# A change to a kernel

A Trainium2 kernel in raw Bass. Each change is traced through the code before it is run; then its result is given, and at the end why.

## The inputs

From the reference program:

~~~python
D_MODEL = 1024
BATCH = 1
SEQ = 512
DEPTH = 2
GRID_W = 64
D_MIX = D_MODEL
ATTN_WIDTH = D_MIX // 2
SSD_WIDTH = D_MIX - ATTN_WIDTH
HEAD_DIM = 64
N_Q_HEADS = ATTN_WIDTH // HEAD_DIM
N_KV_HEADS = 2
KV_WIDTH = N_KV_HEADS * HEAD_DIM
Q_BLOCK = 128
ROPE_THETA = 10000.0
ROPE_AXIS_DIM = HEAD_DIM // 2
SSD_HEAD_DIM = 64
SSD_HEADS = SSD_WIDTH // SSD_HEAD_DIM
SSD_GROUPS = 2
D_STATE = 128
D_CONV = 5
CONV_PAD = D_CONV // 2
CHUNK = 128
CONV_CH = SSD_WIDTH + 2 * SSD_GROUPS * D_STATE
DT_MIN = 0.001
DT_MAX = 0.1
D_IN_PROJ = ATTN_WIDTH + 2 * KV_WIDTH + SSD_WIDTH + CONV_CH + 2 * SSD_HEADS
D_FF = -(-8 * D_MODEL // (3 * 256)) * 256
EPS = 1e-6
DEPTH_2 = 1
HG_HEADS = 8
HG_HEAD_DIM = 128
HG_WIDTH = HG_HEADS * HG_HEAD_DIM
HG_CHUNK = 64
LRU_WIDTH = D_MODEL
LRU_HEADS = 8
LRU_HEAD_DIM = LRU_WIDTH // LRU_HEADS
LRU_CONV = 4
LRU_C = 8.0
CONV_WIDTH = D_MODEL
CONV_KERNEL = 31
N_BRANCH = 3
D_FF_2 = 2816
_first_inputs = second_inputs
_narrow_inputs = second_inputs
def setup_inputs(seed=0):
    out = dict(first_inputs(seed))
    for name, value in second_inputs(seed + 1).items():
        if name != "x":
            out[name + "_2"] = value
    return out
def setup_inputs(seed=0):
    import zlib
    import numpy as np
    out = dict(_drawn_inputs(seed))
    spreads = {}
    factors = {'q_norm_w': 8.0,
     'k_norm_w': 8.0,
     'cv_dw_b_2': 3.15,
     'cv_ln_g_2': 5.155,
     'cv_ln_b_2': 5.108}
    for name, (base, spread) in spreads.items():
        noise = np.random.default_rng([zlib.crc32(name.encode()), seed]).standard_normal(out[name].shape)
        drawn = base * np.exp(spread * noise) if base else spread * noise
        out[name] = __import__('jax').numpy.asarray(drawn.astype(out[name].dtype))
    for name, factor in factors.items():
        out[name] = (out[name] * factor).astype(out[name].dtype)
    return out
~~~

## The kernel

This version passes the check below. Parts that the changes do not touch are left out, as marked.

~~~python
import numpy as np
import concourse.bass as bass
from concourse import mybir
F32 = mybir.dt.float32
F32R = mybir.dt.float32r
U8 = mybir.dt.uint8
ALU = mybir.AluOpType
ACT = mybir.ActivationFunctionType
AX = mybir.AxisListType.X
P = 128
T = 512
D = 1024
# ... lines 13 to 16 left out
RAW = 4
SPL = 4
LOOK = 3
SLOT = 1024
# ... lines 21 to 27 stand in the diff
LAST = len(LEVELS) + 2
TAPS = 31
MIX_PART = {"hf": 1024, "hq": 0, "hg": 3072, "ca": 6144, "cb": 7168}
MIX_ORDER = [(what, j + i) for j in range(0, 6, 2) for group in (("hf",), ("hq",), ("hg",), ("ca", "cb")) for i in range(2) for what in group]
MIX_ORDER += [(what, j) for group in (("hf", "hq", "hg"), ("ca", "cb")) for j in (6, 7) for what in group]
# ... lines 33 to 39 left out
ADD_FFN = (1, 3, 4, 6)
# ... lines 41 to 43 left out
TOKEN_NORM = (0, 2, 6)
GROUP = {
# ... lines 46 to 53 stand in the diff
    **dict.fromkeys(["shi", "sq", "hsq", "rsq", "rosq", "csq", "sv"], "square"),
    **dict.fromkeys(["root", "hroot", "rroot", "roroot", "croot"], "rooted"),
    **dict.fromkeys(["hlo", "flo", "ylo", "yls", "sslo", "tlo", "tlob"], "xlow"),
    **dict.fromkeys(["hhi", "fhi", "yhi", "yhs", "sshi", "thi", "thib"], "xhigh"),
# ... lines 58 to 73 left out
        for part, down in zip(PARTS, DOWN):
# ... lines 75 to 80 left out
        for part, down in zip(PARTS, DOWN):
# ... lines 82 to 112 left out
def columns():
# ... lines 114 to 119 left out
    for name, k in (("fnorm", 8), ("nf1", 8), ("nmix2", 8), ("bin", 88), ("lb", 8), ("hgn", 1), ("lcw", 32),
                    ("lcb", 8), ("lgb", 16), ("lam", 8), ("cvw", 8 * TAPS), ("cvb", 8), ("cvg", 8), ("cvn", 8),
                    ("nf2", 8), ("nfin", 8), ("eps", 1), ("eps5", 1), ("one", 1),
                    ("row0", 1), ("row1", 1)):
        at[name] = n
        n += k
# ... lines 126 to 132 stand in the diff
    "dve_macc dve_cacc dve_max dve_merge dve_mul dve_nrm dve_own dve_pick dve_runb pe_run dve_rf dve_rf0 "
    "dve_rcs dve_root5 dve_rope dve_ry dve_scale dve_stadd dve_tap dve_ulo dve_w dve_w45 dve_xbt dve_xc dve_xd dve_xlow dve_xscale "
    "dve_xtd pool_ya dve_yl dve_yv dve_yz dve_zout pe_cums pe_dec pe_gates pe_lp pe_off pe_ones pe_pv pe_qk pe_prod "
    "pe_ro pe_sc pe_half pe_slot pe_st pe_token pe_turn pe_yb pe_yt act_ytc pool_sac pe_far pe_near dve_up dve_tots dve_warm dve_rolo act_dt act_qhigh dve_qlow "
).split()
TIMES = {
# ... lines 139 to 168 left out
    "up": (("dve", 0.46316),), "pick": (("dve", 0.38827),), "spread": (("act", 0.61122),), "half": (("act", 1.2432),),
    "ry": (("dve", 1.2117),), "ylo": (("dve", 0.6499),), "tap": (("dve", 0.75),), "xbt": (("dve", 1.6509),),
    "ldecay": (("act", 0.59921),), "lclip": (("dve", 1.8772),), "llog": (("act", 0.33339),), "ldiff": (("dve", 1.5808),),
# ... lines 172 to 178 stand in the diff
DELAY = {"v": 0.38043, "zsilu": 0.77358, "pace1": 0.37491, "pace2": 6.0781, "turned": 0.81963, "sums": 0.30369, "ss": 1.401,
         "hsum": 0.075925, "picked": 0.55886, "lru": 5.6906, "sq": 0.27228, "third": 0.17664, "merged": 0.20081, "until": 0.087442}
# ... lines 181 to 183 left out
FUNCTIONS = {
    **dict.fromkeys("root hroot hsq rroot dta ex dexp gsq exp small rln dd eb roroot ldecay llog lmult croot".split(), LOG_EXP),
    **dict.fromkeys("silu zsilu xsilu cvsilu qsilu gsilu".split(), "silu"),
    **dict.fromkeys("fk qsig gsig cbsig gact bsig".split(), "sigmoid"),
# ... lines 188 to 197 stand in the diff
class Order:
    def __init__(self):
        self.slots = plan()
# ... lines 201 to 204 left out
        self.bank, self.after = {}, {}
# ... lines 206 to 208 left out
        self.used = 0
        self.slot_of, self.final, self.low, self.rhs, self.token = {}, {}, {}, {}, {}
        self.first, self.pair_of, self.product_end, self.products = {}, {}, {}, 0
        self.halved = set()
# ... lines 213 to 216 left out
    def add(self, *step):
        group = GROUP.get(step[0], step[0])
        self.count[group] = self.n[step] = self.count.get(group, 0) + 1
        self.steps.append(step)
        t = self.now
        if FUNCTIONS.get(step[0], self.functions) != self.functions:
            self.functions = FUNCTIONS[step[0]]
            self.engine_end["act"] += 1.28
        for engine, us in TIMES.get(step[0], ()):
            t = self.engine_end[engine] = max(t, self.engine_end[engine]) + us
            if engine == "pe":
                self.now = t
            t += HANDOVER
        self.end[step] = t
        return step
# ... lines 232 to 235 left out
        self.bank[key], self.after[key] = b, self.emptied[b]
    def free(self, key, *evictions):
        b = self.bank[key]
        self.held.discard(b)
        self.emptied[b] = list(evictions)
        self.bank_end[b] = max(self.end[step] for _, step in evictions)
# ... lines 242 to 245 left out
    def advance(self, look=LOOK):
        while self.next_split < min(self.next_slot + look, self.used + SPL, len(self.slots)):
            k = self.next_split
            if k - RAW in self.pair_of and not self.summed(self.pair_of[k - RAW]):
                break
# ... lines 251 to 257 stand in the diff
        self.load()
    def slot(self, name, i, r0, c0):
# ... lines 260 to 269 left out
    def spawn(self, chain):
        self.chains.append([self.now, chain])
# ... lines 272 to 303 left out
    def until(self, *steps):
        while any(self.end.get(s, self.now + 1) > self.now for s in steps):
            yield 0.1
    def added(self, *steps):
        while any(s not in self.n for s in steps):
            yield 0.1
# ... lines 310 to 445 left out
        for pair in SEVEN[f]:
# ... lines 447 to 456 left out
        for part, rows in zip(PARTS, DOWN):
# ... lines 458 to 493 left out
    def seven(self, f, gate, up, i, up0, j):
# ... lines 495 to 497 left out
        slots = self.slot(gate, i, 0, j * P), self.slot(up, i, 0, up0 + j * P)
# ... lines 499 to 524 left out
    def combined(self, f):
        yield self.add("sv", f)
        for k in range(4):
            if k < 3:
                done = self.add("ss", f, k)
            else:
                done = self.add("sd", f)
            yield done
            yield self.add("sshi", f, k)
            self.add("sslo", f, k)
# ... lines 535 to 553 stand in the diff
        p = ("out", ADD_FFN[f], j)
        self.rhs[p] = ("F", f)
# ... lines 556 to 565 left out
        for r in PARTS[-1]:
            _, i, nr = self.slot_of[p, r]
# ... lines 568 to 674 left out
    def to_tokens(self, l):
# ... lines 676 to 679 left out
        for i in range(2):
            self.take(("xT", l, i), "side")
            last = self.add("xT", l, i)
# ... lines 683 to 853 left out
    def recurrences(self, *pair):
# ... lines 855 to 859 left out
        for k in range(len(LEVELS) + 1):
            if k > 0:
                for i in pair:
                    up = self.add("up", i, k)
# ... lines 864 to 867 left out
            for i in pair:
                last = self.add("lp", i, k)
# ... lines 870 to 947 left out
    def lru_in(self, j):
# ... lines 949 to 953 left out
        self.spawn(self.lru(j))
        self.product(("lg", j), ("H", 6), "w_in_mix_2", 0, 5120 + j * P)
        self.spawn(self.lru_gate(j))
    def lru_gate(self, j):
# ... lines 958 to 964 stand in the diff
    def lru(self, j):
        if j < 2:
            yield from self.until(("ylo", 7))
# ... lines 968 to 976 left out
        for i in range(2):
            self.take(("gates", j, i), "side")
        yield self.add("gates", j)
        if j > 0:
# ... lines 981 to 987 stand in the diff
        yield self.add("llog", j)
        yield self.add("ldiff", j)
# ... lines 990 to 1053 left out
    def block2(self):
# ... lines 1055 to 1081 left out
            self.free(("hq", j), ("act_qsilu", self.add("qsilu", j)))
        def last_gate(j):
            if j >= 2:
                yield from self.added(("ry", j - 2))
            yield 0.0
            self.free(("hg", j), ("act_gsilu", self.add("gsilu", j)))
        def conv_value(j):
            yield 0.0
            self.free(("ca", j), ("act_ca", self.add("ca", j)))
        taken = {"hf": first_gate, "hq": queries, "hg": last_gate, "ca": conv_value, "cb": self.conv_gate}
        for what, j in MIX_ORDER:
            self.product((what, j), ("H", 6), m, 0, MIX_PART[what] + j * P)
            self.spawn(taken[what](j))
# ... lines 1095 to 1145 left out
        for _ in range(2):
# ... lines 1147 to 1153 left out
def build(nc, xkeep, stream, xin, vecs, consts, masks, limits, rope, hbias, gates, out):
# ... lines 1155 to 1166 left out
    WR = sb("WR", 16, [RAW, SLOT])
# ... lines 1168 to 1172 left out
    MSF = sb("MSF", 164, [len(LEVELS), 64])
# ... lines 1174 to 1197 left out
    TS = sb("TS", 206, [2, 3, T])
    WS = sb("WS", 48, [SPL, SLOT])
# ... lines 1200 to 1202 left out
    RQ = sb("RQ", 0, [4, T])
    ROT = sb("ROT", 148, [2, T])
    COS = sb("COS", 152, [T])
    SIN = sb("SIN", 154, [T])
    Z = sb("Z", 156, [CH, T])
    XBC = sb("XBC", 164, [DT, T])
# ... lines 1209 to 1216 left out
    DTR = sb("DTR", 206.25, [CH, 16])
# ... lines 1218 to 1226 left out
    SD = sb("SD", 130, [7, CH, 16])
# ... lines 1228 to 1243 left out
    GB = sb("GB", 12, [2, T])
    YL = sb("YL", 0, [DT, T])
# ... lines 1246 to 1251 left out
    SGA = sb("SGA", 152, [2, T])
# ... lines 1253 to 1255 left out
    HB = sb("HB", 132, [D])
    CU = sb("CU", 164, [DT, T])
    VH = sb("VH", 180, [CH, D])
    MG = sb("MG", 180, [DT, T])
    SOF = sb("SOF", 204, [768])
    LX = sb("LX", 196, [2, T])
    GG = sb("GG", 200, [2, T])
# ... lines 1263 to 1265 left out
    GI = sb("GI", 78, [T])
# ... lines 1267 to 1271 left out
    PS = [nc.alloc_psum_tensor(f"PS{i}", [P, 512], F32) for i in range(8)]
    IDN, ONES, BONES, TRIF, TRIB, UP, LOW = (CON[:, i, :] for i in range(7))
# ... lines 1274 to 1282 stand in the diff
    PRS = (PR[:, 0, :], PR[:, 1, :], SGB[:, 1, :], RQ[:, 3, :], RQ[:, 0, :])
    NORM_COLUMN = (at["nmix", 0], at["nffn", 0], at["nmix", 1], at["nffn", 1], at["fnorm"], at["nf1"], at["nmix2"], at["nf2"], at["nfin"])
    offset = [0]
    for _, _, _, nr, _, ncol in o.slots:
# ... lines 1287 to 1298 left out
    def slot_tiles(k):
        part = slice(0, o.slots[k][3] * o.slots[k][5])
        return WR[:, k % RAW, part], WHI[:, k % SPL, part], WLO[:, k % SPL, part]
    def weights(k):
        size = o.slots[k][3] * o.slots[k][5]
        hi, lo = WHI[:, k % SPL, 0:size], WLO[:, k % SPL, 0:size]
# ... lines 1305 to 1310 stand in the diff
        b = SEVEN[f].index(j) % 2
        return (x[:, b, :, :].rearrange("p u c -> p (u c)") for x in (TS, THI, TLO))
    def block_weights(f, j, u):
        k_gate, k_up = o.slot_of["seven", f, j]
# ... lines 1315 to 1342 left out
    def halves(l, t):
        src = RQ[:, (2 + t) % 4, :]
# ... lines 1345 to 1359 left out
        def wait_ge(self, sem, value):
            if self.passed.get(id(sem), 0) < value:
                self.passed[id(sem)] = value
                self.engine.wait_ge(sem, value)
# ... lines 1364 to 1387 left out
    def tensor_engine(e):
# ... lines 1389 to 1396 left out
        for _ in range(3):
            e.matmul(PS[7][:, :], WARM[:, 0:P], WARM[:, :], start=True, stop=True)
        for step in o.steps:
# ... lines 1400 to 1438 left out
            elif kind == "srow":
                f, j, u, r = a
                bank, half, fresh = PRODUCTS[u]
                k_gate, k_up = o.slot_of["seven", f, j]
# ... lines 1443 to 1542 left out
            elif kind == "hrow":
                p, r, h = a
                k, i, nr = o.slot_of[p, r]
                out, part = PS[o.bank[*p, h]], HALVES[h]
# ... lines 1547 to 1696 left out
            elif kind == "lp":
# ... lines 1698 to 1706 left out
                if k < len(LEVELS):
                    for c in range(CH):
                        for b in (0, 64):
                            block = slice(c * P + b, c * P + b + 64)
# ... lines 1711 to 1767 left out
    def scalar_engine(e):
        q = Waits(e)
        own = [0]
        def settle(instruction):
            own[0] += 1
            instruction.then_inc(S["act_own"], 1)
            q.wait_ge(S["act_own"], own[0])
# ... lines 1775 to 1780 left out
        for step in o.steps:
# ... lines 1782 to 1786 left out
            if kind == "high":
                k, = a
                raw, hi, lo = slot_tiles(k)
                q.wait_ge(s_w[k % RAW], 16 * (k // RAW + 1))
                if k >= SPL:
                    q.wait_ge(S["pe_slot"], k - SPL + 1)
                if k in o.halved:
                    hi, raw = hi[:, T:2 * T], raw[:, T:2 * T]
                e.copy(hi, raw).then_inc(S["act_high"], 1)
# ... lines 1796 to 1804 left out
            elif kind == "sshi":
                f, k = a
                q.wait_ge(S["dve_scale"], n["ss", f, k] if k < 3 else n["sd", f])
# ... lines 1808 to 1812 left out
            elif kind == "thi":
                f, j = a
                total, hi, _ = sums(f, j)
                q.wait_ge(S["dve_scale"], n["tsum", f, j])
                e.copy(hi, total).then_inc(S["act_xhigh"], 1)
# ... lines 1818 to 1824 stand in the diff
                q.wait_ge(S["pe_prod"], o.product_end[f, j, 2 * k])
                if k == 0 and two_before(f, j) is not None:
                    q.wait_ge(S["dve_gs"], n["ww", f, two_before(f, j)])
                bank = PS[o.bank["seven", f, j, 2 * k]]
                e.copy(bank[:, HALVES[1]] if k else first(f, j), bank[:, HALVES[0]]).then_inc(S["act_uhi"], 1)
            elif kind == "uhi":
# ... lines 1831 to 1834 left out
                e.activation(HHI[:, j, :], X[:, j, :], ACT.Copy, scale=norm_weight(m, j)).then_inc(S["act_uhi"], 1)
# ... lines 1836 to 1852 left out
            elif kind == "root":
# ... lines 1854 to 1856 left out
                total = PS[o.bank["sum", m, 0]][:, :]
# ... lines 1858 to 1952 left out
            elif kind == "qhi":
# ... lines 1954 to 1957 left out
                for src, high, low in halves(l, t):
                    last = e.copy(high, src)
# ... lines 1960 to 2041 left out
            elif kind == "small":
# ... lines 2043 to 2045 left out
                e.activation(SMT[:, 1, :], SMT[:, 1, :], ACT.Exp, scale=-1.0).then_inc(S["act_chain"], 1)
                q.wait_ge(S["dve_chain"], 7)
                e.activation(SMT[:, 3, :], SMT[:, 2, :], ACT.Ln).then_inc(S["act_chain"], 1)
            elif kind == "fk":
                j, = a
                p = j % 2
                if j == 0:
                    q.wait_ge(s_spill, 48)
                if j >= 2:
                    q.wait_ge(S["dve_up"], n["up", j - 2, LAST])
# ... lines 2056 to 2058 left out
                e.activation(KB[:, p, :], PS[o.bank["hf", j]][:, :], ACT.Sigmoid, bias=NEGB[:, j:j + 1], scale=-1.0).then_inc(S["act_fk"], 1)
            elif kind == "qsilu":
# ... lines 2061 to 2064 left out
                e.activation(QB[:, j % 2, :], PS[o.bank["hq", j]][:, :], ACT.Silu, bias=vec("bin", j)).then_inc(S["act_qsilu"], 1)
            elif kind == "ca":
                j, = a
                done(q, ("ca", j))
                e.activation(CU[:, j, :], PS[o.bank["ca", j]][:, :], ACT.Identity, bias=vec("bin", 48 + j)).then_inc(S["act_ca"], 1)
            elif kind == "gsilu":
                j, = a
                done(q, ("hg", j))
                if j >= 2:
                    q.wait_ge(S["dve_ry"], n["ry", j - 2])
                e.activation(GB[:, j % 2, :], PS[o.bank["hg", j]][:, :], ACT.Silu, bias=vec("bin", 24 + j)).then_inc(S["act_gsilu"], 1)
            elif kind == "cbsig":
                j, = a
                done(q, ("cb", j))
                if j >= 2:
                    q.wait_ge(S["dve_cu"], n["cu", j - 2])
                e.activation(SGA[:, j % 2, :], PS[o.bank["cb", j]][:, :], ACT.Sigmoid, bias=vec("bin", 56 + j)).then_inc(S["act_cbsig"], 1)
# ... lines 2082 to 2126 left out
            elif kind == "cv0":
# ... lines 2128 to 2131 left out
                e.activation(CVA[:, j % 2, :], CU[:, j, :], ACT.Identity, bias=vec("cvb", j),
                             scale=vec("cvw", 8 * (TAPS - 1) + j)).then_inc(S["act_cv0"], 1)
# ... lines 2134 to 2137 left out
            elif kind == "lx":
# ... lines 2139 to 2142 left out
                e.activation(LX[:, j % 2, :], PS[o.bank["lx", j]][:, :], ACT.Identity, bias=vec("bin", 32 + j)).then_inc(S["act_lx"], 1)
            elif kind == "gelu":
                j, = a
# ... lines 2146 to 2152 stand in the diff
                if j >= 2:
                    q.wait_ge(S["dve_gi"], n["lclip", j - 2])
                else:
                    q.wait_ge(S["dve_xlow"], n["ylo", 7])
                e.activation(XBS[j % 2][:, :], LX[:, j % 2, :], ACT.Identity, bias=vec("lcb", j), scale=vec("lcw", 24 + j)).then_inc(S["act_xb0"], 1)
            elif kind == "gact":
                j, = a
                q.wait_ge(S["pe_gates"], n["gates", j])
# ... lines 2161 to 2167 stand in the diff
                e.activation(GA[:, :], GR[:, :], ACT.Exp, scale=C8[:, j:j + 1])
            elif kind == "llog":
# ... lines 2170 to 2172 left out
                e.activation(GT[:, :], GT[:, :], ACT.Ln, bias=vec("one"), scale=-1.0).then_inc(S["act_gln"], 1)
            elif kind == "lmult":
                j, = a
                q.wait_ge(S["dve_gd"], n["ldiff", j])
                e.activation(GM[:, :], GM[:, :], ACT.Exp, scale=0.5).then_inc(S["act_gm"], 1)
            elif kind == "bsig":
# ... lines 2179 to 2187 left out
                e.activation(dst, PS[o.bank["bg", x, j]][:, :], ACT.Sigmoid, bias=vec("bin", 64 + 8 * x + j)).then_inc(S["act_bsig"], 1)
            elif kind == "yhs":
                x, j = a
                if x == 1:
                    src = YL[:, j, :]
                    q.wait_ge(S["dve_yl"], n["yl", j])
                    done(q, ("br", 0, 7))
                elif x == 2:
                    src = CU[:, j, :]
                    done(q, ("br", 1, 7))
                    q.wait_ge(S["act_cvsilu"], n["cvsilu", j])
                else:
                    src = MG[:, j, :]
# ... lines 2201 to 2219 left out
    def vector_engine(e):
# ... lines 2221 to 2223 left out
        def settle(instruction):
            own[0] += 1
            instruction.then_inc(S["dve_own"], 1)
            q.wait_ge(S["dve_own"], own[0])
        q.wait_ge(s_head, 16)
        for step in o.steps:
# ... lines 2230 to 2237 left out
            elif kind == "ss":
# ... lines 2239 to 2243 left out
                if k > 0:
                    q.wait_ge(S["dve_scale"], n["ss", f, k - 1])
# ... lines 2246 to 2252 left out
                t.then_inc(S["dve_scale"], 1)
            elif kind == "sd":
                f, = a
                q.wait_ge(S["dve_scale"], n["ss", f, 0])
                e.tensor_tensor(SV[:, :, :], X[:, 0:4, HALVES[1]], X[:, 0:4, HALVES[0]], ALU.subtract).then_inc(S["dve_scale"], 1)
            elif kind == "sslo":
                f, k = a
                q.wait_ge(S["act_xhigh"], n["sshi", f, k])
                e.tensor_tensor(SLO[:, k, :, :].rearrange("p r t -> p (r t)"), combination(f, k),
                                SHI[:, k, :, :].rearrange("p r t -> p (r t)").bitcast(F32), ALU.subtract).then_inc(S["dve_xlow"], 1)
            elif kind == "tsum":
                f, j = a
                k_gate, k_up = o.slot_of["seven", f, j]
                (gate, _, _), (up, _, _) = slot_tiles(k_gate), slot_tiles(k_up)
                for k in (k_gate, k_up):
                    q.wait_ge(s_w[k % RAW], 16 * (k // RAW + 1))
                used = two_before(f, j)
                if used is None:
                    q.wait_ge(S["dve_xlow"], n["sslo", f, 3])
# ... lines 2272 to 2286 stand in the diff
                q.wait_ge(S["act_xhigh"], n["thi", f, j])
                e.tensor_tensor(lo, total, hi.bitcast(F32), ALU.subtract).then_inc(S["dve_xlow"], 1)
            elif kind == "tlob":
                f, j = a
                k = o.slot_of["seven", f, j][1]
                _, hi, lo = slot_tiles(k)
                q.wait_ge(S["act_xhigh"], n["thib", f, j])
                e.tensor_tensor(lo[:, 0:T], WS[:, k % SPL, 0:T], hi[:, 0:T].bitcast(F32), ALU.subtract).then_inc(S["dve_xlow"], 1)
            elif kind == "pd":
                f, j = a
                q.wait_ge(S["act_uhi"], n["snap", f, j, 0])
                q.wait_ge(S["pe_prod"], o.product_end[f, j, 1])
                q.wait_ge(S["dve_xlow"], n["flo", f, j - 2])
                e.tensor_tensor(HF[:, j % 2, HALVES[0]], PS[o.bank["seven", f, j, 1]][:, HALVES[0]], first(f, j), ALU.subtract
                                ).then_inc(S["dve_gs"], 1)
            elif kind == "ww":
                f, j = a
                q.wait_ge(S["pe_prod"], o.product_end[f, j, 5])
                settle(e.tensor_tensor(HF[:, j % 2, HALVES[1]], PS[o.bank["seven", f, j, 1]][:, HALVES[0]], first(f, j), ALU.subtract))
                bank = PS[o.bank["seven", f, j, 0]]
                e.tensor_tensor(bank[:, HALVES[1]], bank[:, HALVES[1]], HF[:, j % 2, HALVES[1]], ALU.subtract).then_inc(S["dve_gs"], 1)
            elif kind == "gs" and a[1] in SEVEN[a[0]]:
# ... lines 2309 to 2313 left out
                e.tensor_tensor(SQ[:, j % 2, :], PS[o.bank["seven", f, j, 0]][:, :], RS[:, :], ALU.mult).then_inc(S["dve_gs"], 1)
# ... lines 2315 to 2318 left out
                e.tensor_tensor(HF[:, j % 2, :], PS[o.bank["seven", f, j, 2]][:, :], HF[:, j % 2, :], ALU.add).then_inc(S["dve_gs"], 1)
# ... lines 2320 to 2330 left out
                settle(e.tensor_tensor(HF[:, 0, :], PS[o.bank["part", f, j]][:, :], RS[:, :], ALU.mult))
# ... lines 2332 to 2373 left out
                e.scalar_tensor_tensor(HF[:, j % 2, :], X[:, j, :], norm_weight(m, j), RS[:, :], ALU.mult, ALU.mult).then_inc(S["dve_scale"], 1)
# ... lines 2375 to 2386 left out
                e.tensor_tensor(HLO[:, j, :], HF[:, j % 2, :], HHI[:, j, :].bitcast(F32), ALU.subtract).then_inc(S["dve_xlow"], 1)
# ... lines 2388 to 2393 left out
                e.tensor_tensor(SQ[:, j % 2, :], PS[o.bank["gate", f, j]][:, :], RS[:, :], ALU.mult).then_inc(S["dve_gs"], 1)
# ... lines 2395 to 2400 left out
                e.tensor_tensor(HF[:, j % 2, :], SQ[:, j % 2, :], PS[o.bank["up", f, j]][:, :], ALU.mult).then_inc(S["dve_mul"], 1)
# ... lines 2402 to 2404 left out
                e.tensor_tensor(FLO[:, j % PART, :], HF[:, j % 2, :], FHI[:, j % PART, :].bitcast(F32), ALU.subtract).then_inc(S["dve_xlow"], 1)
# ... lines 2406 to 2417 left out
            elif kind == "hadd":
                h, = a
                part, p = HALVES[h], ("out", ADD_FFN[-1], DT - 1)
# ... lines 2421 to 2430 left out
            elif kind == "hscale":
                h, j = a
                part = HALVES[h]
                q.wait_ge(S["act_rooted"], n["hroot", h])
                if j == DT - 1:
                    q.wait_ge(S["dve_add"], n["hadd", h])
# ... lines 2437 to 2440 left out
            elif kind == "qns":
                l, = a
                q.wait_ge(s_con, 32)
                settle(e.tensor_scalar(QNS[:, :], col(l, "qn", 0, 2), 0.125, None, ALU.mult))
            elif kind == "conv":
                l, j = a
                q.wait_ge(S["act_conv0"], n["conv0", l, j])
                acc, src = XBC[:, j, :], PS[o.bank["xbc", l, j]]
# ... lines 2449 to 2455 left out
            elif kind == "dt":
# ... lines 2457 to 2460 left out
                    t = e.scalar_tensor_tensor(DTR[:, c, :], DTR[:, c, :], RSC[:, c:c + 1],
                                               col(l, "dtb", 0, 16), ALU.mult, ALU.add)
# ... lines 2463 to 2469 stand in the diff
                    q.wait_ge(S["dve_rope"], n["rope", l, t - 1])
                w = QNS if t else col(l, "kn", 0, 2)
                e.scalar_tensor_tensor(SGB[:, 2, :], RQ[:, (2 + t) % 4, :], w[:, 0:1], COS[:, :], ALU.mult, ALU.mult)
                e.scalar_tensor_tensor(SGB[:, 3, :], ROT[:, t % 2, :], w[:, 1:2], SIN[:, :], ALU.mult, ALU.mult).then_inc(S["dve_rcs"], 1)
# ... lines 2474 to 2480 left out
            elif kind == "qlo":
                l, t = a
                q.wait_ge(S["act_qhigh"], n["qhi", l, t])
                for src, high, low in halves(l, t):
                    last = e.tensor_tensor(low, src, high.bitcast(F32), ALU.subtract)
                last.then_inc(S["dve_qlow"], 1)
# ... lines 2487 to 2490 left out
            elif kind == "dta":
                l, = a
                x0, sd = DTR[:, :, :], [SD[:, i, :, :] for i in range(7)]
                q.wait_ge(S["dve_dt"], n["dt", l])
                settle(e.tensor_scalar(sd[0], x0, -1.0, None, ALU.mult))
                e.tensor_tensor(sd[0], sd[0], x0, ALU.max).then_inc(S["dve_chain"], 1)
                q.wait_ge(S["act_chain"], 3 * l + 1)
                e.tensor_scalar(sd[2], sd[1], 1.0, None, ALU.add).then_inc(S["dve_chain"], 1)
# ... lines 2499 to 2608 left out
            elif kind == "nrm":
                l, u = a
                k = 2 * u % 8
                q.wait_ge(S["act_exp"], n["exp", l, 2 * u + 1])
# ... lines 2613 to 2619 left out
            elif kind == "small":
                s = [SMT[:, i, :] for i in range(4)]
                lg, lam = vec("lb", 0, 8), vec("lam", 0, 8)
                e.tensor_tensor(s[0], lg, lg, ALU.subtract).then_inc(S["dve_chain"], 1)
# ... lines 2624 to 2628 left out
                e.tensor_scalar(NEGB[:, :], vec("bin", 8, 8), -1.0, None, ALU.mult)
# ... lines 2630 to 2637 left out
                settle(e.tensor_tensor(s[3], s[3], s[2], ALU.add))
                settle(e.tensor_scalar(s[0], s[0], 0.0, None, ALU.max))
# ... lines 2640 to 2646 stand in the diff
                done_chunk(q, ("hv", g), c)
                q.wait_ge(S["act_rooted"], n["root", 6])
                e.scalar_tensor_tensor(VH[:, c, 512 * g:512 * g + 512], PS[o.bank["hv", g, c]][:, :], RSC[:, c:c + 1],
                                       HB[:, 512 * g:512 * g + 512], ALU.mult, ALU.add).then_inc(S["dve_hv"], 1)
# ... lines 2651 to 2655 left out
            elif kind == "rf":
                j, = a
                f, k = FB[:, j % 2, :], KB[:, j % 2, :]
                q.wait_ge(S["act_fk"], n["fk", j])
# ... lines 2660 to 2670 left out
            elif kind == "up":
# ... lines 2672 to 2677 left out
                elif k < LAST:
                    h = 2 ** (k - 2)
                    q.wait_ge(S["dve_tots"], n["tots", j])
                    q.wait_ge(S["dve_up"], n["up", j, k - 1])
# ... lines 2682 to 2685 left out
                else:
                    total = totals(j, P)
                    q.wait_ge(S["pe_near"], n["near", j])
                    e.tensor_scalar(qk[:, 3 * P:T], qk[:, 3 * P:T], total[:, 2:3], None, ALU.mult)
                    e.tensor_scalar(kk[:, 0:P], kk[:, 0:P], total[:, 1:2], None, ALU.mult).then_inc(S["dve_up"], 1)
# ... lines 2691 to 2698 left out
                e.copy_predicated(SAD[:, j % 2, :, :], MSK[:, k, :].unsqueeze(1).to_broadcast([P, CH, 64]),
                                  PS[o.bank["lp", j, k]][:, 0:64 * CH].rearrange("p (c t) -> p c t", c=CH)).then_inc(S["dve_pick"], 1)
            elif kind == "ry":
                j, = a
                q.wait_ge(S["act_rooted"], n["roroot", j])
                q.wait_ge(S["act_gsilu"], n["gsilu", j])
                if j > 0:
                    q.wait_ge(S["dve_xlow"], n["ylo", j - 1])
                settle(e.scalar_tensor_tensor(HF[:, 0, :], PS[o.bank["ro", j]][:, :], vec("hgn"), RS[:, :], ALU.mult, ALU.mult))
                e.tensor_tensor(HF[:, 0, :], HF[:, 0, :], GB[:, j % 2, :], ALU.mult).then_inc(S["dve_ry"], 1)
            elif kind == "ylo":
                j, = a
                q.wait_ge(S["act_xhigh"], n["yhi", j])
                e.tensor_tensor(YLO[:, j, :], HF[:, 0, :], YHI[:, j, :].bitcast(F32), ALU.subtract).then_inc(S["dve_xlow"], 1)
# ... lines 2713 to 2730 left out
            elif kind == "lclip":
                j, = a
                q.wait_ge(S["act_tanh"], n["gact", j])
                e.tensor_scalar(GT[:, :], GT[:, :], -2.0 * TINY, None, ALU.min).then_inc(S["dve_gt"], 1)
                e.tensor_tensor(GI[:, :], GI[:, :], XBS[j % 2][:, :], ALU.mult).then_inc(S["dve_gi"], 1)
            elif kind == "ldiff":
                j, = a
                q.wait_ge(S["act_gln"], n["llog", j])
                e.tensor_tensor(GM[:, :], GM[:, :], GT[:, :], ALU.subtract).then_inc(S["dve_gd"], 1)
            elif kind == "lscan":
                j, = a
                q.wait_ge(S["act_gm"], n["lmult", j])
                q.wait_ge(S["dve_gi"], n["lclip", j])
                settle(e.tensor_tensor(GI[:, :], GI[:, :], GM[:, :], ALU.mult))
# ... lines 2745 to 2751 stand in the diff
                gate = SGA[:, j % 2, :] if x < 2 else third_gate(j)
                got = PS[o.bank["br", x, j]][:, :]
                q.wait_ge(S["act_bsig"], n["bsig", x, j])
                done(q, ("br", x, j))
                if x == 0:
                    e.tensor_tensor(MG[:, j, :], gate, got, ALU.mult).then_inc(S["dve_merge"], 1)
                else:
                    settle(e.tensor_tensor(gate, gate, got, ALU.mult))
                    q.wait_ge(S["dve_merge"], n["merge", x - 1, j])
                    e.tensor_tensor(MG[:, j, :], MG[:, j, :], gate, ALU.add).then_inc(S["dve_merge"], 1)
            elif kind == "yls":
                x, j = a
                src = (YL, CU, MG)[x - 1][:, j, :]
                q.wait_ge(S["act_xhigh"], n["yhs", x, j])
                lo, hi = (MLO, MHI) if x == 3 else (YLO, YHI)
                e.tensor_tensor(lo[:, j, :], src, hi[:, j, :].bitcast(F32), ALU.subtract).then_inc(S["dve_xlow"], 1)
# ... lines 2768 to 2791 left out
    def gpsimd_engine(e):
        q = Waits(e)
        for step in o.steps:
            kind, *a = step
            if kind == "spill":
# ... lines 2797 to 2802 stand in the diff
                e.dma_start(LIM[:, :, :], limits).then_inc(s_lim, 16)
            elif kind == "back":
# ... lines 2805 to 2808 left out
                elif j == 0:
                    q.wait_ge(S["dve_xlow"], n["yls", 1, 7])
                e.dma_start(X[:, j, :], xkeep[:, j * T:(j + 1) * T]).then_inc(s_back[j], 16)
            elif kind == "ya":
                l, c = a
                YA = YAS[c % 2]
                q.wait_ge(s_con, 32)
# ... lines 2816 to 2829 left out
    def sync_engine(e):
        q = Waits(e)
        e.dma_start(VEC[:, 0:DT], vecs[:, 0:DT]).then_inc(s_head, 16)
        for step in o.steps:
# ... lines 2834 to 2837 left out
            elif kind == "constants":
                e.dma_start(VEC[:, DT:nvec], vecs[:, DT:nvec]).then_inc(s_con, 16)
                e.dma_start(CON[:, :, :], consts).then_inc(s_con, 16)
            elif kind == "load":
                k, = a
# ... lines 2843 to 2858 stand in the diff
                if t > 1:
                    q.wait_ge(S["dve_rope"], n["rope", l, t - 2])
# ... lines 2861 to 2863 left out
            elif kind == "kdup":
                l, = a
                q.wait_ge(S["dve_qlow"], n["qlo", l, 0])
                for keys in KDS:
                    e.dma_start(keys[64:P, 0, :].bitcast(F32), keys[0:64, 0, :].bitcast(F32)).then_inc(s_keys, 16)
# ... lines 2869 to 2876 stand in the diff
                    q.wait_ge(S["dve_up"], n["up", 6, LAST])
                else:
                    q.wait_ge(S["pe_gates"], n["gates", j - 2])
                e.dma_start(GW[:, j % 2, :], gates[j, :, :]).then_inc(s_gw[j % 2], 16)
            elif kind == "hstore":
                h, j = a
                q.wait_ge(S["dve_xscale"], n["hscale", h, j + 1])
                e.dma_start(out.rearrange("p (j t) -> p j t", j=DT)[:, j:j + 2, HALVES[h]], X[:, j:j + 2, HALVES[h]]).then_inc(s_out, 16)
        q.wait_ge(s_out, 16 * DT)
# ... lines 2886 to 2892 left out
def shape_constants():
# ... lines 2894 to 2897 left out
    masks = [b == u] + [(b // (2 * h) == u // (2 * h)) & (b % (2 * h) < h) & (u % (2 * h) >= h) for h in LEVELS[:-1]]
    masks = np.stack(masks, 1).astype(np.float32)
# ... lines 2900 to 2913 left out
    rope = np.concatenate([np.cos(ang), sign * np.sin(ang)], 1).astype(np.float32)
    return consts.astype(np.float32), masks, limits, rope
def kernel(**inputs):
# ... lines 2917 to 2929 left out
    stream = np.concatenate(pieces)
# ... lines 2931 to 2960 left out
    hbias = np.ascontiguousarray(np.broadcast_to(a["b_in_mix_2"][0, 2048:3072][None, :], (P, D)))
    gates = np.ascontiguousarray(a["lru_gate_w_2"][0].transpose(1, 2, 0, 3).reshape(8, P, 256))
    consts, masks, limits, rope = shape_constants()
# ... lines 2964 to 2975 left out
~~~

## The check

Each version is built for the chip and then run in the instruction-level simulator with its race detector on. The run must end, and the outputs must be finite and agree with the reference within bounds. A version can fail by a data race, a semaphore race, a deadlock, NaN or inf, wrong values, a read of memory that it has not written, or a refusal by the build. The simulator fills memory that was never written with NaN and refuses most reads of bytes that still belong to an earlier tile.

## Change 1, to the kernel above

~~~diff
--- before.py
+++ after.py
@@ -21,7 +21,7 @@
 PARTS = (range(0, 11), range(11, 22))
 PART = 11
 DOWN = (((0, 6), (6, 5)), ((11, 6), (17, 5)))
-SEVEN = {f: ((5, 6, 8) if f != 2 else (7,)) + (9, 10, 11, 12, 14, 15, 17, 18, 20, 21) for f in range(4)}
+SEVEN = {f: (*range(5 if f != 2 else 8, 15), 16, 17, 18, 20, 21) for f in range(4)}
 PRODUCTS = ((0, 0, True), (1, 0, True), (2, 0, True), (0, 1, False), (0, 0, False), (1, 0, False), (2, 0, False))
 HALVES = (slice(0, T // 2), slice(T // 2, T))
 LEVELS = (1, 2, 4, 8, 16, 32, 64)
@@ -46,8 +46,9 @@
     **dict.fromkeys(["xT", "bT", "zT", "pT"], "turn"),
     **dict.fromkeys(["add", "hadd", "padd"], "add"),
     **dict.fromkeys(["uhi", "snap"], "uhi"),
+    **dict.fromkeys(["gelu", "gact"], "unit"),
     **dict.fromkeys(["gs", "pd", "ww", "cc"], "gs"),
-    **dict.fromkeys(["scale", "ss", "sd", "tsum", "tsumb"], "scale"),
+    **dict.fromkeys(["scale", "ss", "sd", "tsum"], "scale"),
     **dict.fromkeys(["xscale", "hscale"], "xscale"),
     **dict.fromkeys(["sum", "hsum", "rmm", "romm", "cmm", "mean"], "ones"),
     **dict.fromkeys(["acc", "slo"], "acc"),
@@ -126,7 +127,7 @@
     return at, n
 SIGNALS = (
     "act_bsig act_bt act_ca act_cbsig act_chain act_conv0 act_cv0 act_cvout act_cvsilu act_dexp act_half act_spread "
-    "act_ex act_exp act_fk act_gact act_gelu act_gln act_gm act_gsilu act_gsq act_high act_lx "
+    "act_ex act_exp act_fk act_unit act_gln act_gm act_gsilu act_gsq act_high act_lx "
     "act_mu act_prs act_own act_pt act_qsilu act_raw act_root5 act_rooted act_silu act_sof act_square act_tanh act_v act_xb0 "
     "act_xhigh act_uhi act_xsilu act_xta act_yv act_yz act_zsilu dve_acc dve_add dve_cen dve_chain dve_conv dve_cscale "
     "dve_cu dve_da dve_dt dve_gd dve_gi dve_goff dve_gs dve_gt dve_gyb dve_hv dve_low dve_mask "
@@ -172,7 +173,7 @@
     "lmult": (("act", 0.62954),), "lscan": (("dve", 1.732),), "yl": (("dve", 0.46665),), "merge": (("dve", 1.9494),),
     "hrow": (("pe", 0.28709),), "srow": (("pe", 0.36),), "snap": (("act", 0.4),), "pd": (("dve", 0.45),), "ww": (("dve", 1.0),),
     "cc": (("dve", 0.69),), "sv": (("act", 1.4),), "ss": (("dve", 1.8),), "sd": (("dve", 1.25), ("act", 1.4)), "sshi": (("act", 1.03),),
-    "sslo": (("dve", 1.23),), "tsum": (("dve", 2.2),), "thi": (("act", 1.45),), "tlo": (("dve", 1.75),), "tsumb": (("dve", 0.7),), "thib": (("act", 0.55),), "tlob": (("dve", 0.7),), "padd": (("dve", 2.5532),), "hadd": (("dve", 0.48237),), "hsq": (("act", 0.63007),), "hsum": (("pe", 0.51453),),
+    "sslo": (("dve", 1.23),), "tsum": (("dve", 1.45),), "tget": (("pool", 2.5),), "tadd": (("pool", 0.5),), "thi": (("act", 1.45),), "tlo": (("dve", 1.75),), "thib": (("act", 0.55),), "tlob": (("dve", 0.7),), "padd": (("dve", 2.5532),), "hadd": (("dve", 0.48237),), "hsq": (("act", 0.63007),), "hsum": (("pe", 0.51453),),
     "hroot": (("act", 1.5269),), "hscale": (("dve", 0.75962),), "yls": (("dve", 0.24215),), "cen": (("dve", 1.2194),),
     "cscale": (("dve", 0.59131),),
 }
@@ -188,10 +189,12 @@
     "gelu": "gelu",
 }
 AHEAD = 1.409
+ADDING = 3.0
 PR_OF = [i % 3 if i < 8 else (3, 4, 2, 0, 1)[(i - 8) % 5] for i in range(4 * NH)]
 PR_BEFORE = {i: max(k for k in range(i) if PR_OF[k] == PR_OF[i]) for i in range(4 * NH) if PR_OF[i] in PR_OF[:i]}
 TOKEN_BLOCKS = (((0, 0), (1, 0), (2, 0), (3, 0)), ((0, 1), (0, 2), (0, 3), (1, 1)),
                 ((1, 2), (1, 3), (2, 1), (3, 1)), ((2, 2), (3, 2), (2, 3), (3, 3)))
+PAIR_COUNT = {p: i for i, p in enumerate((f, j) for f in SEVEN for j in SEVEN[f])}
 def two_before(f, j):
     i = SEVEN[f].index(j)
     return SEVEN[f][i - 2] if i >= 2 else None
@@ -251,7 +254,7 @@
             self.next_split += 1
             self.spawn(self.split(k, self.add("high", k)))
     def summed(self, pair):
-        return ("tsumb", *pair) in self.n
+        return ("tsum", *pair) in self.n
     def split(self, k, high):
         yield from self.until(high)
         self.low[k] = self.add("low", k)
@@ -535,19 +538,29 @@
     def weight_sums(self, f, j):
         yield from self.added(("sslo", f, 3))
         last = max(k for k, pair in self.pair_of.items() if pair == (f, j))
+        used = two_before(f, j)
+        if used is not None:
+            yield from self.added(("srow", f, used, 2, 3))
+            yield from self.until(("srow", f, used, 2, 3))
+        yield self.add("tget", f, j, 0)
+        yield self.add("tadd", f, j, 0)
+        self.spawn(self.last_sum(f, j, last))
+        yield ADDING
         while last - RAW not in self.low:
             yield 0.1
-        used = two_before(f, j)
         if used is not None:
             yield from self.added(("srow", f, used, 3, 3))
             yield from self.until(("srow", f, used, 3, 3))
         yield self.add("tsum", f, j)
+        self.advance()
         yield self.add("thi", f, j)
         self.add("tlo", f, j)
+    def last_sum(self, f, j, last):
         while self.used + SPL <= last:
             yield 0.1
-        yield self.add("tsumb", f, j)
-        self.advance()
+        yield self.add("tget", f, j, 1)
+        yield self.add("tadd", f, j, 1)
+        yield ADDING
         yield self.add("thib", f, j)
         self.add("tlob", f, j)
     def last_tile(self, f, down, i, j):
@@ -958,7 +971,7 @@
         if j >= 2:
             yield from self.added(("yl", j - 2))
         yield 0.0
-        self.free(("lg", j), ("act_gelu", self.add("gelu", j)))
+        self.free(("lg", j), ("act_unit", self.add("gelu", j)))
     def gate_weights(self, j):
         yield from self.added(("up", 6, LAST) if j < 2 else ("gates", j - 2))
         self.add("gwload", j)
@@ -981,7 +994,7 @@
             yield from self.added(("yl", j - 1))
         gact = self.add("gact", j)
         for i in range(2):
-            self.free(("gates", j, i), ("act_gact", gact))
+            self.free(("gates", j, i), ("act_unit", gact))
         self.add("ldecay", j)
         yield gact
         yield self.add("lclip", j)
@@ -1274,9 +1287,10 @@
     def vec(name, i=0, n=1):
         return VEC[:, at[name] + i:at[name] + i + n]
     S = {name: nc.alloc_semaphore(name) for name in SIGNALS}
-    s_head, s_con, s_rope, s_hb, s_out, s_spill, s_lim, s_keys = (nc.alloc_semaphore(x) for x in ("s_head", "s_con", "s_rope", "s_hb", "s_out", "s_spill", "s_lim", "s_keys"))
+    s_head, s_con, s_tables, s_out, s_spill, s_lim, s_keys = (nc.alloc_semaphore(x) for x in ("s_head", "s_con", "s_tables", "s_out", "s_spill", "s_lim", "s_keys"))
     s_turn = [nc.alloc_semaphore(f"s_turn{i}") for i in range(2)]
     s_x = [nc.alloc_semaphore(f"s_x{i}") for i in range(DT)]
+    s_sum = [nc.alloc_semaphore(f"s_sum{i}") for i in range(2)]
     s_back = [nc.alloc_semaphore(f"s_back{i}") for i in range(DT)]
     s_gw = [nc.alloc_semaphore(f"s_gw{i}") for i in range(2)]
     s_w = [nc.alloc_semaphore(f"s_w{i}") for i in range(RAW)]
@@ -1305,6 +1319,11 @@
         return (x.rearrange("p (r c) -> p r c", r=o.slots[k][3]) for x in (hi, lo))
     def combination(f, k):
         return SUMS[k][:, :, :].rearrange("p r t -> p (r t)")
+    def weights_from(k):
+        size = o.slots[k][3] * o.slots[k][5]
+        return stream[offset[k]:offset[k] + P * size].rearrange("(p n) -> p n", p=P)
+    def added(q, f, j, i):
+        q.wait_ge(s_sum[i], 32 * PAIR_COUNT[f, j] + 32)
     def first(f, j):
         return P1[SEVEN[f].index(j) % 2][:, :]
     def sums(f, j):
@@ -1818,7 +1837,7 @@
             elif kind == "thib":
                 f, j = a
                 k = o.slot_of["seven", f, j][1]
-                q.wait_ge(S["dve_scale"], n["tsumb", f, j])
+                added(q, f, j, 1)
                 e.copy(WHI[:, k % SPL, 0:T], WS[:, k % SPL, 0:T]).then_inc(S["act_xhigh"], 1)
             elif kind == "snap":
                 f, j, k = a
@@ -2146,7 +2165,7 @@
                 if j >= 2:
                     q.wait_ge(S["dve_yl"], n["yl", j - 2])
                 done(q, ("lg", j))
-                e.activation(GG[:, j % 2, :], PS[o.bank["lg", j]][:, :], ACT.Gelu_apprx_tanh, bias=vec("bin", 40 + j)).then_inc(S["act_gelu"], 1)
+                e.activation(GG[:, j % 2, :], PS[o.bank["lg", j]][:, :], ACT.Gelu_apprx_tanh, bias=vec("bin", 40 + j)).then_inc(S["act_unit"], 1)
             elif kind == "xb0":
                 j, = a
                 q.wait_ge(S["act_lx"], n["lx", j])
@@ -2161,7 +2180,7 @@
                 if j > 0:
                     q.wait_ge(S["dve_yl"], n["yl", j - 1])
                 settle(e.activation(GR[:, :], PS[o.bank["gates", j, 0]][:, :], ACT.Sigmoid, bias=vec("lgb", j)))
-                e.activation(GI[:, :], PS[o.bank["gates", j, 1]][:, :], ACT.Sigmoid, bias=vec("lgb", 8 + j)).then_inc(S["act_gact"], 1)
+                e.activation(GI[:, :], PS[o.bank["gates", j, 1]][:, :], ACT.Sigmoid, bias=vec("lgb", 8 + j)).then_inc(S["act_unit"], 1)
                 e.activation(GT[:, :], GR[:, :], ACT.Tanh, scale=C8[:, j:j + 1]).then_inc(S["act_tanh"], 1)
             elif kind == "ldecay":
                 j, = a
@@ -2272,15 +2291,9 @@
                 else:
                     q.wait_ge(S["pe_prod"], o.product_end[f, used, 3])
                 t1, t2, t4 = (TS[:, SEVEN[f].index(j) % 2, i, :] for i in range(3))
-                settle(e.tensor_tensor(t1, gate[:, 0:T], up[:, 0:T], ALU.add))
+                added(q, f, j, 0)
                 settle(e.tensor_tensor(t2, t1, up[:, T:2 * T], ALU.add))
                 e.tensor_tensor(t4, t2, gate[:, T:2 * T], ALU.add).then_inc(S["dve_scale"], 1)
-            elif kind == "tsumb":
-                f, j = a
-                k = o.slot_of["seven", f, j][1]
-                up, _, _ = slot_tiles(k)
-                q.wait_ge(S["pe_slot"], k - SPL + 1)
-                e.tensor_tensor(WS[:, k % SPL, 0:T], up[:, 0:T], up[:, T:2 * T], ALU.add).then_inc(S["dve_scale"], 1)
             elif kind == "tlo":
                 f, j = a
                 total, hi, lo = sums(f, j)
@@ -2463,7 +2476,7 @@
                 t.then_inc(S["dve_dt"], 1)
             elif kind == "rcs":
                 l, t = a
-                q.wait_ge(s_rope, 32 * (l + 1))
+                q.wait_ge(s_tables, 32 * (l + 1))
                 q.wait_ge(S["act_raw"], n["raw", l, 2 + t])
                 q.wait_ge(s_turn[t % 2], 64 * ((3 - t % 2) * l + t // 2 + 1))
                 if t > 0:
@@ -2640,7 +2653,7 @@
                 settle(e.tensor_tensor(s[3], s[3], s[0], ALU.add))
                 settle(e.tensor_scalar(C8[:, :], s[3], -8.0, None, ALU.mult))
             elif kind == "masks":
-                q.wait_ge(s_hb, 32)
+                q.wait_ge(s_tables, 96)
                 settle(e.tensor_copy(MSK[:, :, :], MSF[:, :, :]))
             elif kind == "hv":
                 g, c = a
@@ -2745,7 +2758,7 @@
                 settle(e.tensor_tensor_scan(GR[:, :], GA[:, :], GI[:, :], 0.0, ALU.mult, ALU.add))
             elif kind == "yl":
                 j, = a
-                q.wait_ge(S["act_gelu"], n["gelu", j])
+                q.wait_ge(S["act_unit"], n["gelu", j])
                 e.tensor_tensor(YL[:, j, :], GG[:, j % 2, :], GR[:, :], ALU.mult).then_inc(S["dve_yl"], 1)
             elif kind == "merge":
                 x, j = a
@@ -2797,6 +2810,24 @@
                 for done_x in o.x[step]:
                     x_ready(q, done_x)
                 e.dma_start(xkeep, X[:, :, :].rearrange("p a b -> p (a b)")).then_inc(s_spill, 16)
+            elif kind in ("tget", "tadd"):
+                f, j, i = a
+                k_gate, k_up = o.slot_of["seven", f, j]
+                total = WS[:, k_up % SPL, 0:T] if i else TS[:, SEVEN[f].index(j) % 2, 0, :]
+                if kind == "tadd":
+                    q.wait_ge(s_sum[i], 32 * PAIR_COUNT[f, j] + 16)
+                    block = weights_from(k_up)[:, T:2 * T] if i else weights_from(k_gate)[:, 0:T]
+                    e.dma_start(total, block, accum_op=ALU.add).then_inc(s_sum[i], 16)
+                else:
+                    if i == 1:
+                        q.wait_ge(S["pe_slot"], k_up - SPL + 1)
+                    elif two_before(f, j) is None:
+                        q.wait_ge(S["dve_xlow"], n["sslo", f, 3])
+                    else:
+                        q.wait_ge(S["pe_prod"], o.product_end[f, two_before(f, j), 2])
+                    if PAIR_COUNT[f, j]:
+                        q.wait_ge(s_sum[i], 32 * PAIR_COUNT[f, j])
+                    e.dma_start(total, weights_from(k_up)[:, 0:T]).then_inc(s_sum[i], 16)
             elif kind == "limits":
                 l, = a
                 q.wait_ge(S["dve_rope"], n["rope", l, 4])
@@ -2843,16 +2874,16 @@
                 if k >= RAW:
                     q.wait_ge(S["dve_low"], n[o.low[k - RAW]])
                     if k - RAW in o.pair_of:
-                        q.wait_ge(S["dve_scale"], n[("tsumb", *o.pair_of[k - RAW])])
+                        q.wait_ge(S["dve_scale"], n[("tsum", *o.pair_of[k - RAW])])
                 size = o.slots[k][3] * o.slots[k][5]
-                src = stream[offset[k]:offset[k] + P * size].rearrange("(p n) -> p n", p=P)
-                e.dma_start(WR[:, k % RAW, 0:size], src).then_inc(s_w[k % RAW], 16)
+                part = slice(T if k in o.halved else 0, size)
+                e.dma_start(WR[:, k % RAW, part], weights_from(k)[:, part]).then_inc(s_w[k % RAW], 16)
             elif kind == "tables":
                 l, = a
                 if l > 0:
                     q.wait_ge(S["pe_slot"], o.final["out", 1, 7] + 1)
-                e.dma_start(COS[:, :], rope[:, 0:T]).then_inc(s_rope, 16)
-                e.dma_start(SIN[:, :], rope[:, T:2 * T]).then_inc(s_rope, 16)
+                e.dma_start(COS[:, :], rope[:, 0:T]).then_inc(s_tables, 16)
+                e.dma_start(SIN[:, :], rope[:, T:2 * T]).then_inc(s_tables, 16)
             elif kind == "swap":
                 l, t = a
                 q.wait_ge(S["act_raw"], n["raw", l, 2 + t])
@@ -2869,8 +2900,8 @@
                     e.dma_start(keys[0:64, 1, :].bitcast(F32), keys[64:P, 1, :].bitcast(F32)).then_inc(s_keys, 16)
             elif kind == "vectors":
                 q.wait_ge(S["pe_slot"], o.final["out", 4, 7] + 1)
-                e.dma_start(HB[:, :], hbias).then_inc(s_hb, 16)
-                e.dma_start(MSF[:, :, :], masks).then_inc(s_hb, 16)
+                e.dma_start(HB[:, :], hbias).then_inc(s_tables, 16)
+                e.dma_start(MSF[:, :, :], masks).then_inc(s_tables, 16)
             elif kind == "gwload":
                 j, = a
                 if j < 2:
~~~

### Trace

**Step 1. The hunks, in order.**
- `SEVEN`: 15 entries for f = 0, 1, 3 (5..14, 16, 17, 18, 20, 21), 12 for f = 2. Changes index parity in TS, THI, TLO, P1.
- `GROUP`: `gelu` and `gact` both become group `unit`; `tsumb` leaves `scale`.
- `SIGNALS`: `act_gact` and `act_gelu` replaced by `act_unit`.
- `TIMES`: adds `tget`, `tadd`; drops `tsumb`. `ADDING` and `PAIR_COUNT` are new.
- `summed` and `weight_sums`/`last_sum`: the plan of the new Pool steps.
- `free` in `lru_gate` and `lru`: evictions name `act_unit`.
- Semaphores: `s_rope` and `s_hb` merged into `s_tables`; `s_sum[0..1]` added.
- Helpers `weights_from`, `added`.
- `thib`: waits on `s_sum[1]`.
- `gelu`, `gact` increments and the `yl` wait: `act_unit`.
- `tsum`: first add replaced by `added(q, f, j, 0)`; the `tsumb` branch is removed.
- `rcs`, `masks`, `tables`, `vectors`: `s_tables`, thresholds 32, 64, 96.
- Pool: `tget` copies and `tadd` accumulates into TS part 0 or WS.
- `load`: waits on `tsum` and loads only the second half of a halved slot.

**Step 2. Semaphore supply.** The signal list loses one name. The named DMA list loses one (`s_rope`, `s_hb` become `s_tables`), and `s_sum` adds two. The total is unchanged, so the allocation does not grow.

**Step 3. `s_tables`.** Do three pairs of DMAs on one semaphore confuse a wait? `tables` l = 0 brings 32, l = 1 brings 64, `vectors` brings 96. Table 1 is issued only after `q.wait_ge(S["pe_slot"], o.final["out", 1, 7] + 1)`, at the end of an FFN that follows the layer whose `rcs` waited for 32. `vectors` is issued after `o.final["out", 4, 7] + 1`, past layer 1's `rcs` wait for 64. Each pair has landed before the next is issued, so 64 and 96 mean full completion.

**Step 4. `tget` and `tadd`.** For pair count 0, `tget` adds 16 to `s_sum[0]`, `tadd` waits 16 and adds 16, and `added` waits 32. For count 1, `tget` waits 32, `tadd` waits 48, the consumer waits 64. For count c the same pattern gives 32c, 32c+16, 32c+32. The Trainium skill's DMA page says that DMAs on one queue are not ordered and that an accumulate must wait for the earlier DMA's semaphore; `q.wait_ge(s_sum[i], 32 * PAIR_COUNT[f, j] + 16)` does that. The same page ties accumulation to the GpSimd issuer, which is where the instruction sits.

Could two pairs interleave on Pool, so that the `tget` of count c+1 stands before the `tadd` of count c? That would hang. The chain puts `yield self.add("tget", f, j, 0)` between the two adds, and the driver that resumes chains is left out, as is the spawn point of `weight_sums`. This stays open.

**Step 5. What `tget` overwrites.** TS part 0 of a parity was read by `thi` and `tlo` and by a product of the pair two before. The wait on `o.product_end[f, two_before(f, j), 2]` follows that product in the PE stream; the halves of the sum were needed before the products ran. Which product uses t1 is in left-out lines, though the plan's `("srow", f, used, 2, 3)` agrees with the wait. WS is overwritten after `pe_slot` reaches `k_up - SPL + 1`, the wait that the removed `tsumb` carried.

**Step 6. Partial load.** Who reads the unloaded first half of a halved slot? `high` takes `raw[:, T:2 * T]` for `k in o.halved`. `tsum` reads `up[:, T:2 * T]` and `gate[:, T:2 * T]`. The old readers of `up[:, 0:T]` are gone, replaced by DRAM reads. Lines of `low` are left out. Moving the second `load` wait to `tsum` is sufficient as far as printed, since that is now the only sum on the vector engine that reads WR for a pair, and the wait on `dve_low` before it stays.

**Step 7. The merged `unit` group.** `add` does `self.count[group] = self.n[step] = self.count.get(group, 0) + 1`. After the change `n["gact", j]` counts every `gelu` and every `gact` up to that step. Each of them increments `act_unit` once, in ACT's queue, and `yl` and the bank evictions use `act_unit` with those counts. These agree.

Is `n["gact", j]` used with any other semaphore? Yes. `gact` has a third activation:
`e.activation(GT[:, :], GR[:, :], ACT.Tanh, ...).then_inc(S["act_tanh"], 1)`.
And `lclip`, which the diff does not touch, reads
`q.wait_ge(S["act_tanh"], n["gact", j])`.
`act_tanh` receives one increment per `gact` and none from `gelu` (its changed line increments `act_unit` alone). Before the change, n was j + 1 and matched. Now it is j + 1 plus the number of `gelu` steps that stand earlier.

**Step 8. Running it.** j = 0: if `gelu` 0 stands before `gact` 0, then n is at least 2, and `act_tanh` is 1 after `gact` 0. `lclip` 0 then needs the tanh of `gact` 1. If `gact` 0 comes first, n = 1 and `lclip` 0 passes.

j = 1: ACT's `gact` 1 waits `q.wait_ge(S["dve_yl"], n["yl", 0])`, and `yl` 0 waits for `act_unit` at `n["gelu", 0]`. For `gact` 1 to proceed, `gelu` 0 must therefore already have been done on ACT's in-order queue. So n["gact", 1] is at least 3, counting `gact` 0, `gelu` 0 and `gact` 1. `act_tanh` is only 2 after `gact` 1.

`lclip` 1 then needs a third tanh, from `gact` 2. That step waits on `dve_yl` at `n["yl", 1]`. `yl` 1 multiplies by GR, the scan result that depends on GI and GT from `lclip` 1, and the plan adds it later on the same DVE queue. DVE waits for ACT and ACT waits for DVE.

A middle trip, j = 4, would need at least 9 against 5; the last, j = 7, at least 15 while all eight tanh increments sum to 8. No schedule satisfies these.

**Step 9. Could something unseen supply the increments?** The `gelu` branch is printed complete at its increment and gives `act_tanh` nothing. No other printed line increments `act_tanh`, and the old count j + 1 fits exactly one increment per `gact`. Part of `GROUP` is left out, but the free lines in the diff use the merged counter for both kinds, which agrees with the merge.

**Step 10. Weighing.** The new DMA sums are guarded as far as printed, with the Pool interleaving open. The certain fault is `lclip`'s wait on `act_tanh` with a count taken from the wider group. It is met in the second block's LRU branch, at j = 0 or at the latest j = 1, on every plan that the printed waits permit. A threshold that is too high only delays the reader, so no stale read precedes it. The forecast is a deadlock.

Verdict before the run: it deadlocks (chance of passing: 3 in 100).

### Result

The version deadlocked.

~~~text
DeadlockException: Deadlock detected!
simulate(): machine quiescent with 43 timeline(s) still parked — deadlock:
  core 0 I-18386: parked on SemWait { wait: SyncWait { sync_type: semaphore, id: 240, ant_name: Some("s_sum0"), wait_mode: sem_ge_imm, wait_value: Some(32), wait_reg: None }, receive_overhead_ns: 7 }
  core 0 I-24454: parked on SemWait { wait: SyncWait { sync_type: semaphore, id: 165, ant_name: Some("dve_mul"), wait_mode: sem_ge_imm, wait_value: Some(5), wait_reg: None }, receive_overhead_ns: 8 }
  core 0 I-27852: parked on SemWait { wait: SyncWait { sync_type: semaphore, id: 240, ant_name: Some("s_sum0"), wait_mode: sem_ge_imm, wait_value: Some(32), wait_reg: None }, receive_overhead_ns: 8 }
  core 0 I-296: parked on SemWait { wait: SyncWait { sync_type: semaphore, id: 177, ant_name: Some("dve_scale"), wait_mode: sem_ge_imm, wait_value: Some(13), wait_reg: None }, receive_overhead_ns: 0 }
  core 0 I-3167: parked on SemWait { wait: SyncWait { sync_type: semaphore, id: 186, ant_name: Some("dve_xlow"), wait_mode: sem_ge_imm, wait_value: Some(18), wait_reg: None }, receive_overhead_ns: 29 }
[cut]
~~~

## Trying a fix

Two timelines are parked on `s_sum0` at 32: `tsum` of pair count 0 needs 32*0 + 32 on DVE, and only `tget` of count 1 needs 32*1 on Pool. A Pool queue that had reached `tadd` 0 would supply the increment, so `tget` 1 stands ahead of it. The first two pairs have no `used`, both chains wake on `sslo`, and the yield inside `yield self.add("tget", f, j, 0)` likely lets the second chain in; step 4 left this open. `last_sum` has the same yield. A repair that keeps the thresholds must, on each `s_sum`, place each pair's add ahead of the next pair's get and place pairs in `PAIR_COUNT` order, since the thresholds assume both. Step 7's separate slip, `lclip` waiting on `act_tanh` with the `unit` count, would hang later; one tanh per `gact` needs j + 1.

~~~diff
--- before.py
+++ after.py
@@ -543,6 +543,5 @@
             yield from self.added(("srow", f, used, 2, 3))
             yield from self.until(("srow", f, used, 2, 3))
-        yield self.add("tget", f, j, 0)
-        yield self.add("tadd", f, j, 0)
+        yield from self.block_sum(f, j, 0)
         self.spawn(self.last_sum(f, j, last))
         yield ADDING
@@ -556,9 +555,13 @@
         yield self.add("thi", f, j)
         self.add("tlo", f, j)
+    def block_sum(self, f, j, i):
+        before = [pair for pair, count in PAIR_COUNT.items() if count == PAIR_COUNT[f, j] - 1]
+        yield from self.added(*(("tadd", *pair, i) for pair in before))
+        self.add("tget", f, j, i)
+        yield self.add("tadd", f, j, i)
     def last_sum(self, f, j, last):
         while self.used + SPL <= last:
             yield 0.1
-        yield self.add("tget", f, j, 1)
-        yield self.add("tadd", f, j, 1)
+        yield from self.block_sum(f, j, 1)
         yield ADDING
         yield self.add("thib", f, j)
@@ -2744,5 +2747,5 @@
             elif kind == "lclip":
                 j, = a
-                q.wait_ge(S["act_tanh"], n["gact", j])
+                q.wait_ge(S["act_tanh"], j + 1)
                 e.tensor_scalar(GT[:, :], GT[:, :], -2.0 * TINY, None, ALU.min).then_inc(S["dve_gt"], 1)
                 e.tensor_tensor(GI[:, :], GI[:, :], XBS[j % 2][:, :], ALU.mult).then_inc(S["dve_gi"], 1)
~~~

With no yield between the two adds and each pair held until the previous `tadd` is placed, Pool meets 32c, 32c + 16 and 32c + 32 in order for both semaphores. `gact` runs in order of j, so j + 1 matches its tanh. The remaining risk lies in left-out code: the plan order of `tlob` against `tlo`, the readers of a halved slot in `low`, and another use of the `unit` counts. No semaphore or space is added. A pass is likely. Chance of passing: 77 in 100.

The patched version passed the check.

The pass confirms that `tget`/`tadd` placed together in pair order, with `lclip` waiting for j + 1, clears the hang; the patched version was not run on a chip. The patch cures the fault and gives up only the chance of placing other Pool steps between the two. No run tested the hold on the previous pair or the `lclip` line alone. That the yield let the second chain in was a guess at the left-out driver.

## Why change 1 failed

The rule is in the code: Pool's stream follows `o.steps`, so a wait there must not need an increment that is placed later in the same stream. Before the change each of these sums was a single add on the vector engine, inside `tsum` or `tsumb`, with no second member that another chain could separate from it. A chip would hang too: the Trainium skill's page on debugging hangs names an unsatisfiable set of semaphore waits as a cause.

The trace in hindsight. The outcome was forecast rightly, but by a cause that this run never met, so step 10's "It is met in the second block's LRU branch" is false. Step 10 ranked `lclip` first with "The certain fault is `lclip`'s wait on `act_tanh`"; the run stopped at the first two pairs.

Step 4 asked the right question ("Could two pairs interleave on Pool") and left it open on the left-out driver. The result settles it: they did.

The second fault in steps 7 to 9 holds up in the code, by the counts given there for j = 1, 4 and 7. No run showed it by itself, since the earlier hang comes first. The patched version lacks it: `gact` still shares the `unit` group, but `lclip` waits on `act_tanh` for j + 1.

Step 5 rested partly on left-out lines.

To carry over. When a planner generates instructions from interleaved chains and a change adds a pair whose second member satisfies the next pair's first wait, check that the next pair's first member cannot be placed ahead of this pair's second member on the same in-order engine. A `yield` between the two members allows it unless something holds the next pair back until the second member is placed.
